# A change to a kernel

A Trainium2 kernel in raw Bass. Each change is traced through the code before it is run; then its result is given, and at the end why.

## The inputs

From the reference program:

~~~python
D_MODEL = 1024
BATCH = 1
SEQ = 1024
DEPTH = 1
DEC_BATCH = 8
DEC_SEQ = 1
PAST_LEN = 4096
PAGE_SIZE = 128
MEM_LEN = 256
CONV_CH = 512
CONV_WIDTH = 31
SWA_HEADS = 8
SWA_KV_HEADS = 2
SWA_GROUP = SWA_HEADS // SWA_KV_HEADS
SWA_HEAD_DIM = 64
WINDOW = 128
BLOCK = WINDOW
SWA_SCALE = SWA_HEAD_DIM ** -0.5
MEM_HEADS = 4
MEM_HEAD_DIM = 128
MEM_SCALE = MEM_HEAD_DIM ** -0.5
REL_BUCKETS = 32
REL_MAX_DIST = 128
PEER_HEADS = 8
PEER_N_KEYS = 128
PEER_N_EXPERTS = PEER_N_KEYS * PEER_N_KEYS
PEER_DK = 128
PEER_DK_HALF = PEER_DK // 2
PEER_TOPK = 16
PEER_BLOCK = 128
N_BRANCH = 3
EPS = 1e-6
NEG_INF = -1e30
W_GLU = 2 * CONV_CH
W_Q = SWA_HEADS * SWA_HEAD_DIM
W_KV = SWA_KV_HEADS * SWA_HEAD_DIM
W_QM = MEM_HEADS * MEM_HEAD_DIM
W_GATE = N_BRANCH * D_MODEL
IN_COLS = W_GLU + W_Q + 2 * W_KV + W_QM + W_GATE
IN_SPLITS = (W_GLU, W_GLU + W_Q, W_GLU + W_Q + W_KV, W_GLU + W_Q + 2 * W_KV, W_GLU + W_Q + 2 * W_KV + W_QM)
~~~

The reference program's inputs, by name, type and shape:

~~~text
x_prompt: float32 [1, 1024, 1024]
x_sample: float32 [8, 1, 1024]
cache_conv: float32 [1, 8, 30, 512]
cache_swa_k: float32 [1, 8, 128, 2, 64]
cache_swa_v: float32 [1, 8, 128, 2, 64]
cache_mem_k: float32 [1, 8, 256, 4, 128]
cache_mem_v: float32 [1, 8, 256, 4, 128]
mem_prompt: float32 [1, 256, 1024]
rel_bias_table: float32 [32, 8]
norm1_g: float32 [1, 1024]
w_in: float32 [1, 1024, 5376]
conv_dw_w: float32 [1, 31, 512]
conv_dw_b: float32 [1, 512]
conv_ln_g: float32 [1, 512]
conv_ln_b: float32 [1, 512]
w_conv_out: float32 [1, 512, 1024]
swa_sinks: float32 [1, 8]
w_swa_out: float32 [1, 512, 1024]
mem_norm_g: float32 [1, 1024]
w_mem_kv: float32 [1, 1024, 1024]
w_mem_out: float32 [1, 512, 1024]
w_out: float32 [1, 1024, 1024]
norm2_g: float32 [1, 1024]
peer_w_q: float32 [1, 1024, 1024]
peer_keys: float32 [1, 8, 2, 128, 64]
peer_w_down: float32 [1, 16384, 1024]
peer_w_up: float32 [1, 16384, 1024]
final_norm_g: float32 [1024]
~~~

## The kernel

This version passes the check below. Parts that the changes do not touch are left out, as marked.

~~~python
from contextlib import ExitStack
import concourse.bass as bass
from concourse import mybir
import math
import numpy as np
ALU = mybir.AluOpType
ACT = mybir.ActivationFunctionType
AX = mybir.AxisListType
F32 = mybir.dt.float32
U32 = mybir.dt.uint32
P = 128
D = 1024
SEQ = 1024
NB = 8
T = SEQ + NB
KD = D // P
# ... lines 17 to 19 left out
CH = 512
# ... lines 21 to 26 left out
MSCALE = 128 ** -0.5
NEG = -1e30
EPS = 1e-6
LINE = 384
HEADS = 8
# ... lines 32 to 37 left out
WRING = 6
# ... lines 39 to 43 left out
def build_kernel(nc, x_prompt, x_sample, xT, memT, w_chunks, w_gates, w_o, w_q, keysT, bias_tab, onehot, sinks_bc,
# ... lines 45 to 47 left out
    scratch_line = nc.dram_tensor("scratch_line", (HEADS, LINE), F32, kind="Internal").ap()
    scratch_vs = nc.dram_tensor("scratch_vs", (NB, P), F32, kind="Internal").ap()
    scratch_x1 = nc.dram_tensor("scratch_x1", (T, D), F32, kind="Internal").ap()
    scratch_xb = nc.dram_tensor("scratch_xb", (NB, D), F32, kind="Internal").ap()
# ... lines 52 to 54 left out
    with ExitStack() as ctx:
        arena = ctx.enter_context(nc.sbuf_tensor("arena", [P, 52100], F32))
        consts = ctx.enter_context(nc.sbuf_tensor("constants", [P, 1000], F32))
        psum = ctx.enter_context(nc.psum_tensor("psum", [P, 8, 512], F32))
        def sem(name):
            return ctx.enter_context(nc.semaphore(name))
        def at(offset, *shape):
            n = math.prod(shape)
            v = arena[:, offset:offset + n]
            names = "abcde"[:len(shape)]
            if len(shape) > 1:
                v = v.rearrange(f"p ({' '.join(names)}) -> p {' '.join(names)}",
                                **{n: s for n, s in zip(names, shape)})
            return v
        ident = consts[:, 0:128]
        ones = consts[:, 128:256]
        eps = consts[:, 256:257]
# ... lines 72 to 78 left out
        hT = at(0, KD, T)
# ... lines 80 to 90 left out
        MG = 32768
        mergedT = at(MG, NT, KD, P)
        mergedS = at(MG + NT * KD * P, KD, NB)
        RG = MG + KD * T
        initialised = sem("initialised")
        loads = sem("loads")
# ... lines 97 to 104 left out
        n_stores = [0]
        def store(eng, dst, src):
            n_stores[0] += 16
            eng.dma_start(dst, src).then_inc(stores, 16)
        sq = at(MG, 2, T)
        sig = at(MG + 2 * T, 2, T)
        mT = at(MG + 4 * T, KD, MEM)
        std = at(RG + WRING * 1024, T)
        stdm = at(RG + WRING * 1024 + T, MEM)
# ... lines 114 to 119 stand in the diff
        h_ready = sem("h_ready")
        chunk_done = sem("chunk_done")
        set_free = [sem("psum_set0_free"), sem("psum_set1_free")]
        sig_ready = sem("sig_ready")
# ... lines 124 to 140 stand in the diff
                    if i >= WRING:
                        sp.wait_ge(chunk_done, i - WRING + 1)
                    sp.dma_start(wr[:, i % WRING], w_chunks[i]).then_inc(w_here[i % WRING], 16)
                store(sp, conv_s[:, 0:HALO - 1, :], cache_conv[:, 1:HALO, :])
                store(sp, k_s[:, 0:WIN - 1, :], cache_k[:, 1:WIN, :])
                store(sp, v_s[:, 0:WIN - 1, :], cache_v[:, 1:WIN, :])
            @block.gpsimd
            def _(pool):
                pool.memset(ident, 0.0).then_inc(initialised, 1)
                pool.memset(ones, 1.0).then_inc(initialised, 1)
                pool.memset(eps, EPS).then_inc(initialised, 1)
                pool.iota(iota16, [[1, TOPK]], base=0, channel_multiplier=0,
                          allow_small_or_imprecise_dtypes=True).then_inc(initialised, 1)
# ... lines 154 to 178 stand in the diff
                        if c >= 2:
                            act.wait_ge(set_free[1], c - 1)
                        act.activation(sig[:, c % 2, :].rearrange("p (g n) -> p g n", g=3), src, ACT.Sigmoid)\
                           .then_inc(sig_ready, 1)
                        act.wait_ge(sig_ready, c + 1)
                        act.sem_inc(set_free[0], 1)
                        continue
                    if kind == "k":
                        act.activation(kN[:, 0, :], psum[:, 6, 0:P], ACT.Copy)
                        act.activation(kN[0:NB, 1, :], psum[0:NB, 6, P:2 * P], ACT.Copy)
                        dst = kT[:, P:P + T].rearrange("p (g n) -> p g n", g=3)
                    elif kind == "v":
                        for b in range(2):
                            act.activation(vN[:, 1 + 4 * b:5 + 4 * b, :],
                                           psum[:, 3 * (i % 2) + b, :].rearrange("p (t n) -> p t n", n=P), ACT.Copy)
# ... lines 194 to 198 left out
                    act.activation(dst, src, ACT.Copy).then_inc(set_free[i % 2], 1)
            @block.tensor
            def _(pe):
                pe.wait_ge(initialised, 5)
                for k in range(2 * KD):
                    pe.wait_ge(squared, k + 1)
                    if k < KD:
                        for g in range(3):
                            mm = pe.matmul(psum[:, g, 0:GC], ones, sq[:, k % 2, g * GC:(g + 1) * GC],
                                           start=(k == 0), stop=(k == KD - 1))
                    else:
                        mm = pe.matmul(psum[:, 3, 0:MEM], ones, sq[:, k % 2, 0:MEM],
# ... lines 211 to 217 stand in the diff
                    s = 3 * (i % 2)
                    for k in range(KD):
                        if i == 0:
                            pe.wait_ge(h_ready, k + 1)
                        first, last = k == 0, k == KD - 1
                        if kind in ("a", "b", "k", "q", "qm"):
                            for g in range(3):
                                mm = pe.matmul(psum[:, s + g, 0:GC], w[:, k, :], hT[:, k, g * GC:(g + 1) * GC],
                                               start=first, stop=last)
                    if kind == "k":
                        for k in range(KD):
                            pe.matmul(psum[:, 6, 0:P], hT[:, k, SEQ - P:SEQ], w[:, k, :],
                                      start=(k == 0), stop=(k == KD - 1))
                        for k in range(KD):
                            mm = pe.matmul(psum[0:NB, 6, P:2 * P], hT[:, k, SEQ:T], w[:, k, :],
                                           start=(k == 0), stop=(k == KD - 1))
                    if kind == "v":
                        for t in range(NT):
                            for k in range(KD):
                                pe.matmul(psum[:, s + t // 4, (t % 4) * P:(t % 4 + 1) * P],
                                          hT[:, k, t * P:(t + 1) * P], w[:, k, :],
                                          start=(k == 0), stop=(k == KD - 1))
                        for k in range(KD):
                            mm = pe.matmul(psum[0:NB, s + 2, 0:P], hT[:, k, SEQ:T], w[:, k, :],
# ... lines 242 to 245 left out
                        for t in range(2):
                            for k in range(KD):
                                mm = pe.matmul(psum[:, s + t, 0:P], mT[:, k, t * P:(t + 1) * P], w[:, k, :],
                                               start=(k == 0), stop=(k == KD - 1))
                    mm.then_inc(chunk_done, 1)
            @block.vector
            def _(dve):
                n = [0]
                def link(ins):
# ... lines 255 to 265 stand in the diff
                                             op0=ALU.mult, op1=ALU.mult).then_inc(h_ready, 1)
                for c in range(NC):
                    dve.wait_ge(chunk_done, 2 * c + 2)
                    dve.wait_ge(sig_ready, c + 1)
                    dve.tensor_tensor(uT[:, c, HALO:HALO + T].rearrange("p (g n) -> p g n", g=3), groups(1),
                                      sig[:, c % 2, :].rearrange("p (g n) -> p g n", g=3), ALU.mult)\
                       .then_inc(set_free[1], 1)
                dve.wait_ge(padded, 3)
                dve.wait_ge(set_free[1], NC)
# ... lines 275 to 299 left out
        with nc.Block() as block:
# ... lines 301 to 335 left out
            def _(act):
# ... lines 337 to 341 left out
                act.activation(lastu[0:HALO], psum[0:HALO, 6, :].rearrange("p (c n) -> p c n", c=NC), ACT.Copy)\
                   .then_inc(u_rows, 1)
                act.activation(lastsu[0:NB], psum[0:NB, 7, :].rearrange("p (c n) -> p c n", c=NC), ACT.Copy)\
                   .then_inc(u_rows, 1)
                for g in range(3):
                    act.wait_ge(lvar, g + 1)
                    act.activation(lnstd[:, g, :], psum[:, 3 + g, 0:GC], ACT.Sqrt, bias=eps, scale=1.0 / CH)\
                       .then_inc(lstd, 1)
                for g in range(3):
                    for c in range(NC):
                        y = yT[:, c, g * GC:(g + 1) * GC]
                        act.wait_ge(lnorm, g * NC + c + 1)
                        act.activation(y, y, ACT.Silu, bias=lnb[:, c:c + 1], scale=lng[:, c:c + 1])\
# ... lines 355 to 362 left out
                store(sp, v_p, vN[:, NT, :])
                store(sp, v_s[:, WIN - 1, :], vN[0:NB, NT + 1, :])
                for t in range(2):
                    store(sp, mk_p[t * P:(t + 1) * P, :], memN[:, t, 0:CH])
                    store(sp, mv_p[t * P:(t + 1) * P, :], memN[:, t, CH:2 * CH])
                sp.wait_ge(stores, n_stores[0])
        WT = 6
        A0 = MG + WT * KD * P
        bias = at(A0, HEADS, 2 * P)
# ... lines 372 to 382 stand in the diff
            return kv_slots[b % KV].rearrange("p (h n) -> p h n", h=NC)
        def ring_values(b):
            return kv_slots[(NB + b) % KV].rearrange("p (t n) -> p t n", t=2)
        ck = at(Q0 + 2048, NB, WIN + 1)
        cv = at(Q0 + 3080, NB, P)
        bias_s = at(Q0 + 4104, 2, WIN + 1)
        csig = at(Q0 + 4362, 2 * P)
        assert Q0 + 4362 + 2 * P <= 52100
        QM = 30400
# ... lines 392 to 397 left out
        pmt = at(QM + 1922, 2, 32)
        flip = at(QM + 1986, P)
        cgw = at(8256, 2, KD + NC, P)
        vlast = at(8256 + 2 * 1536, NB, P)
        GRING = 6
        gw = [cgw[:, i] for i in range(2)] + [at(RG + i * 1536, KD + NC, P) for i in range(GRING - 2)]
        stat = small[:, 0:320]
        units = [("swa", n, h) for n in range(NT) for h in range(2)] + [("mem", n, 0) for n in range(NT)]
        NU = len(units)
# ... lines 407 to 418 stand in the diff
        s_done = sem("scores_done")
        pre_done = sem("maxima_done")
        exp_done = sem("exp_done")
        norm_done = sem("probs_normed")
        t_done = sem("probs_turned")
        tev_done = sem("turned_probs_copied")
        pv_done = sem("pv_done")
        o_done = sem("attention_copied")
        mk_turned = sem("mem_k_turned")
# ... lines 428 to 431 left out
        kv_here = [sem(f"sample_memory{i}_here") for i in range(KV)]
# ... lines 433 to 440 left out
        spv = sem("sample_pv")
        so = sem("sample_attention_copied")
        cgw_here = [sem("conv_gate_weights0_here"), sem("conv_gate_weights1_here")]
        gw_here = [sem(f"gate_weights_here{i}") for i in range(GRING)]
        cpair = sem("conv_pair_done")
        cgate = sem("conv_gate_ready")
        ctaken = sem("conv_pair_taken")
        WG = WT // 2
        assert NU == KD * WG
# ... lines 450 to 467 stand in the diff
                    sp.dma_start(bias_s[c * NB:(c + 1) * NB], src).then_inc(bias_s_here, 16)
                sp.wait_ge(vs_out, 16)
                sp.dma_start(vlast[0:1], scratch_vs.rearrange("(o b) d -> o b d", o=1)).then_inc(smp_in, 16)
                def memory(i):
                    if i < NB:
                        sp.dma_start(ring_keys(i), memkT[i]).then_inc(kv_here[i % KV], 16)
                    else:
                        sp.dma_start(ring_values(i - NB), cache_mv[i - NB].rearrange("(t p) n -> p t n", p=P))\
                          .then_inc(kv_here[i % KV], 16)
# ... lines 477 to 481 left out
                        sp.dma_start(cgw[:, m % 2], w_gates[3 * m]).then_inc(cgw_here[m % 2], 16)
                    if m == KD - 1:
                        sp.wait_ge(norm_done, 2 * NT)
                        for i in range(2, KV):
                            memory(i)
                    if m >= KD:
                        sp.dma_start(gw[m - KD], w_gates[m - KD]).then_inc(gw_here[m - KD], 16)
                for i in range(KV, 2 * NB):
                    sp.wait_ge(kv_used, i - KV + 1)
# ... lines 491 to 498 stand in the diff
                                   pattern=[[1, P]], channel_multiplier=1).then_inc(tab_fill, 1)
                pool.memset(bias0[:, :, 0:P], NEG).then_inc(bias_ready, 1)
                pool.memset(qmask, 0.0).then_inc(masked, 1)
                pool.memset(qmmask, 0.0).then_inc(masked, 1)
                pool.wait_ge(masked, 2)
                for c in range(NC):
                    qm_d = bass.AP(tensor=arena.ap().tensor if callable(arena.ap) else arena, offset=QM + c * NB,
                                   ap=[[52100, P], [33, NB]])
                    pool.tensor_copy(qm_d, qT[:, c, SEQ:T]).then_inc(masked, 1)
                    qmm_d = bass.AP(tensor=arena.ap().tensor if callable(arena.ap) else arena,
                                    offset=QM + 256 + 33 * c * NB, ap=[[52100, P], [33, NB]])
                    pool.tensor_copy(qmm_d, qmT[:, c, SEQ:T]).then_inc(masked, 1)
                pool.wait_ge(smp_in, 48)
# ... lines 512 to 521 stand in the diff
                mm.then_inc(mk_turned, 1)
                pe.wait_ge(bias_here, 16)
                pe.wait_ge(tab_fill, 3)
                for h in range(HEADS):
                    mm = pe.matmul(psum[:, h // 2, (h % 2) * 256:(h % 2) * 256 + 256], flip, flipped[:, h, :],
                                   start=True, stop=True)
                mm.then_inc(unflipped, 1)
                pe.wait_ge(mk_copied, 2)
                pe.wait_ge(bias_ready, 3)
                for s in range(NU + 2):
                    if s < NU:
# ... lines 533 to 538 left out
                        for i in range(4):
                            if kind == "swa":
                                j, c = i // 2, 2 * hf + i % 2
                                rows = slice(64 * j, 64 * j + 64)
                                mm = pe.matmul(S[:, i, :], qT[rows, c, n * P:(n + 1) * P],
                                               kT[rows, n * P:n * P + 2 * P], start=True, stop=True)
                            else:
                                mm = pe.matmul(S[:, i, :], qmT[:, i, n * P:(n + 1) * P], memKT[:, i, :],
                                               start=True, stop=True)
                        mm.then_inc(s_done, 1)
# ... lines 549 to 557 stand in the diff
                            pe.matmul(psum[:, 7, 0:2 * P], cgw[:, m % 2, k, :], hT[:, k, cols],
                                      start=(k == 0), stop=(k == KD - 1))
                        for c in range(NC):
                            mm = pe.matmul(psum[:, 7, 2 * P:4 * P], cgw[:, m % 2, KD + c, :], yT[:, c, cols],
                                           start=(c == 0), stop=(c == NC - 1))
                        mm.then_inc(cpair, 1)
                    if 1 <= s <= NU:
                        u = s - 1
                        pe.wait_ge(norm_done, u + 1)
                        if u >= 1:
# ... lines 568 to 636 left out
            def _(dve):
# ... lines 638 to 642 left out
                dve.wait_ge(unflipped, 1)
                dve.wait_ge(bias_ready, 3)
                for s in range(NU + 1):
# ... lines 646 to 651 left out
                    if s < NU:
# ... lines 653 to 658 left out
                        if kind == "swa":
                            bb = (bias if n else bias0)[:, 4 * hf:4 * hf + 4, :]
# ... lines 661 to 688 left out
                dve.wait_ge(kv_used, NB)
                link(dve.tensor_reduce(mxm[0:32], psum[0:32, 2, 0:MEM], AX.X, ALU.max))
                dve.tensor_scalar(nmm[0:32], mxm[0:32], -MSCALE, None, ALU.mult).then_inc(smax, 1)
                dve.wait_ge(sexp, 2)
                link(dve.tensor_tensor(rss[0:32], rss[0:32], ess[0:32], ALU.add))
                link(dve.reciprocal(rds[0:32], rss[0:32]))
                dve.tensor_tensor(sw, sw, rds[0:32].unsqueeze(2).broadcast_to([32, 2, WIN + 1]), ALU.mult)\
                   .then_inc(snorm, 1)
                link(dve.reciprocal(rdm[0:32], rsm[0:32]))
# ... lines 698 to 706 stand in the diff
                                   psum[:, 4 + t, :].rearrange("p (h n) -> p h n", h=NC), ACT.Copy)\
                       .then_inc(mk_copied, 1)
                act.wait_ge(unflipped, 1)
                turned_back = psum[:, 0:4, :].rearrange("p b (h k) -> p (b h) k", k=2 * P)
                act.activation(bias, turned_back, ACT.Copy).then_inc(bias_ready, 1)
                act.activation(bias0[:, :, P:2 * P], turned_back[:, :, P:2 * P], ACT.Copy).then_inc(bias_ready, 1)
                for s in range(NU + 2):
                    if 1 <= s <= NU:
                        act.wait_ge(cpair, s)
# ... lines 716 to 718 left out
                    if s < NU:
# ... lines 720 to 725 left out
                        for i in range(4):
                            src = prob[:, b, i, :] if kind == "swa" else S[:, i, :]
                            ins = act.activation(prob[:, b, i, :], src, ACT.Exp, bias=nm[:, b, i:i + 1],
                                                 scale=1.0 if kind == "swa" else MSCALE,
                                                 accum_out=rs[:, b, i:i + 1])
                        ins.then_inc(exp_done, 1)
                    if 1 <= s <= NU:
# ... lines 733 to 736 left out
                        act.activation(probT[:, u % 2],
                                       psum[:, 4:6, :].rearrange("p b (i n) -> p (b i) n", n=P), ACT.Copy)\
                           .then_inc(tev_done, 1)
                    if s >= 2:
# ... lines 741 to 749 left out
                        act.activation(dst, src, ACT.Copy).then_inc(o_done, 1)
                act.wait_ge(smax, 1)
                act.activation(ess[0:32], ess[0:32], ACT.Exp)
                for j in range(2):
                    ins = act.activation(ps_[0:32, j, :], ps_[0:32, j, :], ACT.Exp, bias=nms[0:32, j:j + 1],
# ... lines 755 to 757 left out
                act.activation(psm[0:32], psum[0:32, 2, 0:MEM], ACT.Exp, bias=nmm[0:32], scale=MSCALE,
                               accum_out=rsm[0:32]).then_inc(sexp, 1)
                act.wait_ge(sturn, 1)
                act.activation(pst, psum[:, 4, 0:64].rearrange("p (j r) -> p j r", j=2), ACT.Copy).then_inc(scopy, 1)
                act.activation(pmt, psum[:, 4, 64:128].rearrange("p (j r) -> p j r", j=2), ACT.Copy)\
                   .then_inc(scopy, 1)
                act.activation(pslast[0:1], psum[0:1, 5, 0:64].rearrange("p (j r) -> p j r", j=2), ACT.Copy)\
# ... lines 765 to 767 left out
                act.activation(qT[:, :, SEQ:T], psum[:, 6, 0:32].rearrange("p (c b) -> p c b", b=NB), ACT.Copy)\
                   .then_inc(so, 1)
                act.wait_ge(kv_used, 2 * NB)
                act.activation(qmT[:, :, SEQ:T], psum[:, 7, 0:32].rearrange("p (c b) -> p c b", b=NB), ACT.Copy)\
# ... lines 772 to 788 left out
        with nc.Block() as block:
# ... lines 790 to 797 left out
            def _(pe):
                for i, (m, br, g) in enumerate(pairs):
# ... lines 800 to 807 left out
                    for k in range(KD):
                        pe.matmul(psum[:, b, 0:n], w[:, k, :], hT[:, k, cols], start=(k == 0), stop=(k == KD - 1))
# ... lines 810 to 846 left out
        xb = at(0, NT, D)
        wq = at(8192, KD, D)
        keys = at(16384, HEADS, 2 * NKEYS)
        scur = at(18432, HEADS, 2, NKEYS)
        xcur = at(20480, D)
        x1cur = at(21504, D)
        gfb = at(22528, D)
        ybuf = at(23552, D)
# ... lines 855 to 880 left out
        xnext = at(E1 + 3328, D)
        assert E1 + 3328 + D <= MG
        wo = at(RG, KD, D)
        x1s = at(RG + 8192, D)
        xbs = at(RG + 9216, D)
        xin = at(21504, 2, D)
        g2b = at(23552, D)
        rowD = at(MG, DRING, D)
        rowU = at(MG + DRING * D, URING, D)
        R2 = NB * HEADS
        st2 = small[:, 320:352]
        st3 = small[:, 352:400]
        hsum, hrec = st3[:, 0:8], st3[:, 8:16]
# ... lines 894 to 900 stand in the diff
        x1_done = sem("x1_done")
        x1_sq = sem("x1_squared")
        x1_std = sem("x1_std")
        x1_rec = sem("x1_reciprocal")
        xb_done = sem("xb_done")
        wq_here = sem("peer_w_q_here")
        key_zero = sem("key_zero")
        xnext_ready = sem("next_x_copied")
        xT_done = sem("xb_turned")
# ... lines 910 to 955 left out
        def copy_xT(act, r):
            act.activation(xbT[:, :, 0:r], psum[:, 4:6, :].rearrange("p b (k n) -> p (b k) n", n=P)[:, :, 0:r],
                           ACT.Copy).then_inc(xT_copied, 1)
        def copy_q(act, r):
            act.activation(pqT[:, :, 0:r], psum[:, 6:8, :].rearrange("p b (k n) -> p (b k) n", n=P)[:, :, 0:r],
                           ACT.Copy).then_inc(pq_copied, 1)
        def copy_scores(act, dst, r):
            act.activation(dst[0:r].rearrange("p (b h) n -> p b (h n)", b=4), psum[0:r, 4:8, :], ACT.Copy)\
# ... lines 964 to 1008 left out
                            pick[:, h], idN[:, h * TOPK:(h + 1) * TOPK])
        def gates_shift(link):
            link(nc.vector.tensor_tensor(gateN, best, best[:, :, 0:1].broadcast_to(gate_full), ALU.subtract))
        def gates_norm(link):
            link(nc.vector.tensor_reduce(hsum, gateN, AX.X, ALU.add))
            link(nc.vector.reciprocal(hrec, hsum))
            link(nc.vector.tensor_tensor(gateN, gateN, hrec.unsqueeze(2).broadcast_to(gate_full), ALU.mult))
        HALF = SLOTS // 2
        with nc.Block() as block:
# ... lines 1018 to 1024 stand in the diff
                        sp.wait_ge(x1_out[n % 2], 16 * (n // 2))
                        sp.wait_ge(xb_done, n - 1)
                    if n < NT:
# ... lines 1028 to 1034 stand in the diff
                        sp.dma_start(keys[64:128, :, NKEYS:2 * NKEYS], keysT[64:128]).then_inc(wq_here, 16)
                    if 1 <= n:
                        sp.wait_ge(x1_done, n)
                        sp.dma_start(scratch_x1[(n - 1) * P:n * P, :], xin[:, (n - 1) % 2, :])\
                          .then_inc(x1_out[(n - 1) % 2], 16)
                sp.wait_ge(x1_done, NT + 1)
                sp.dma_start(scratch_x1[SEQ:T, :], x1s[0:NB, :]).then_inc(x1_out[0], 16)
                sp.wait_ge(xb_done, NT + 1)
                sp.dma_start(scratch_xb, xbs[0:NB, :]).then_inc(smp_out, 16)
                sp.wait_ge(smp_out, 16)
# ... lines 1045 to 1047 left out
            def _(pool):
# ... lines 1049 to 1052 left out
                for j in range(HALF):
# ... lines 1054 to 1057 left out
                    pool.indirect_dma_start(rowD[:, j % DRING, :], None, w_down,
                                            bass.IndirectOffsetOnAxis(ap=idD[:, j:j + 1], axis=0))\
                        .then_inc(gD[j % DRING], 16)
                pool.wait_ge(sel, 24 * HEADS)
                pool.tensor_copy(idD[:, HALF:], idN[:, HALF:]).then_inc(ids_ready, 1)
            @block.tensor
            def _(pe):
                for n in range(NT + 1):
                    r = tile_rows(n)
                    if n >= 2:
                        pe.wait_ge(x1_done, n - 1)
                    for k in range(KD):
# ... lines 1070 to 1082 stand in the diff
                        pe.wait_ge(xT_copied, 1)
                        for h in range(HEADS):
                            query_head(pe, h, P)
                        pe.wait_ge(pq_copied, 1)
                        score_keys(pe, P)
                pe.wait_ge(xb_done, 2)
                pe.wait_ge(sc_copied, 1)
                turn_x(pe, xb[:, 1, :], P)
                pe.wait_ge(xT_copied, 2)
                for h in range(HEADS):
# ... lines 1093 to 1096 left out
            def _(dve):
                link = linker(dve, 0)
                def residual_and_norm(n):
                    r = tile_rows(n)
                    x1 = xin[:, n % 2, :] if n < NT else x1s[0:NB, :]
                    dst = xb[:, n, :] if n < NT else xbs[0:NB, :]
                    dve.wait_ge(o_mm, n + 1)
                    dve.wait_ge(x_here[n % 2], 16 * (n // 2 + 1))
                    dve.tensor_tensor(x1.rearrange("p (h n) -> p h n", h=2), x1.rearrange("p (h n) -> p h n", h=2),
                                      psum[0:r, 2 * (n % 2):2 * (n % 2) + 2, :], ALU.add).then_inc(x1_done, 1)
                    dve.wait_ge(x1_std, n + 1)
                    dve.reciprocal(st2[0:r, n:n + 1], st2[0:r, n:n + 1]).then_inc(x1_rec, 1)
                    dve.wait_ge(x1_rec, n + 1)
                    dve.scalar_tensor_tensor(out=dst, in0=x1, scalar=st2[0:r, n:n + 1], in1=g2b[0:r, :],
                                             op0=ALU.mult, op1=ALU.mult).then_inc(xb_done, 1)
                def dots_of_block_0(first, last):
                    for j in range(first, last):
                        dve.wait_ge(gD[j % DRING], (j // DRING + 1) * 16)
# ... lines 1115 to 1128 stand in the diff
                    residual_and_norm(n)
                    dots_of_block_0(done[n - 4], done[n - 3])
                    if n < HEADS:
                        block_keys(link, n)
                        block_ids(link, n)
                gates_shift(link)
                dots_of_block_0(done[-1], HALF)
                dve.wait_ge(sel_exp, 1)
                gates_norm(link)
                dve.tensor_copy(gateD, gateN.rearrange("p h k -> p (h k)")).then_inc(gates_moved, 1)
            @block.scalar
            def _(act):
                act.wait_ge(initialised, 5)
                for n in range(NT + 1):
                    r = tile_rows(n)
                    x1 = xin[:, n % 2, :] if n < NT else x1s[0:NB, :]
                    dst = xb[:, n, :] if n < NT else xbs[0:NB, :]
                    s_ = st2[0:r, n:n + 1]
                    act.wait_ge(x1_done, n + 1)
# ... lines 1148 to 1154 stand in the diff
                        copy_xT(act, P)
                        act.wait_ge(pq_done, 1)
                        copy_q(act, P)
                        act.wait_ge(sc_done, 1)
                        copy_scores(act, scur_heads, P)
                act.wait_ge(xT_done, 2)
                copy_xT(act, P)
                act.wait_ge(pq_done, 2)
                copy_q(act, P)
# ... lines 1164 to 1168 left out
        G0 = MG + (DRING + URING) * D
# ... lines 1170 to 1175 left out
        ys = at(G0 + 1024, D)
        ysq = at(G0 + 2048, D)
        acc = at(G0 + 4096, D)
        x1keep = at(G0 + 3072, D)
        xbc = at(0, NB, D)
# ... lines 1181 to 1221 left out
        with nc.Block() as block:
# ... lines 1223 to 1234 left out
            def _(pool):
                def step(it):
                    down, before, select, _, _ = kind(it)
                    last = isinstance(it, int) and it == NT
                    for j in range(LAG if last else SLOTS):
# ... lines 1240 to 1258 left out
                        if has_up(it, j):
                            wait_row_used(pool, it, j)
                            u = (j - LAG) % SLOTS
                            pool.indirect_dma_start(rowU[:, j % URING, :], None, w_up,
                                                    bass.IndirectOffsetOnAxis(ap=idU[:, u:u + 1], axis=0))\
                                .then_inc(gU[j % URING], 16)
                        if down and not begun(it, j):
                            wait_loop(pool, dot_done, it * SLOTS + j - DRING + 1)
                            pool.indirect_dma_start(rowD[:, j % DRING, :], None, w_down,
                                                    bass.IndirectOffsetOnAxis(ap=idD[:, j:j + 1], axis=0))\
                                .then_inc(gD[j % DRING], 16)
                        if last and j == 8:
                            pool.wait_ge(lists_in, 32)
                            for b in range(NB):
                                pool.indirect_dma_start(rowD[:, b, :], None, w_down,
                                                        bass.IndirectOffsetOnAxis(ap=idcols[:, b:b + 1], axis=0))\
                                    .then_inc(gD[b], 16)
                        if last and j == 36:
                            for b in range(NB):
                                pool.wait_ge(sdot, b + 1)
                                pool.indirect_dma_start(rowD[:, b, :], None, w_up,
                                                        bass.IndirectOffsetOnAxis(ap=idcols[:, b:b + 1], axis=0))\
# ... lines 1281 to 1416 left out
            def _(act):
                def squares(n):
# ... lines 1419 to 1421 left out
                    act.activation(msq, msq, ACT.Sqrt, bias=eps, scale=1.0 / D).then_inc(y_std, 1)
                def step(it):
# ... lines 1424 to 1431 left out
                    for j in range(LAG if last else SLOTS):
                        if j == 2 and score and not samples:
                            act.activation(xnext, xb[:, bass.ds(it + 2, 1), :].rearrange("p a d -> p (a d)"),
                                           ACT.Copy).then_inc(xnext_ready, 1)
# ... lines 1436 to 1465 left out
                        if last and j == LAG - 3:
# ... lines 1467 to 1469 left out
                            act.activation(msq[0:NB], msq[0:NB], ACT.Sqrt, bias=eps[0:NB], scale=1.0 / D)\
                               .then_inc(systd, 1)
                        if has_up(it, j):
# ... lines 1473 to 1480 left out
                            act.activation(diag[:, j % 4, :], ident, ACT.Copy, scale=coef[:, u:u + 1])\
                               .then_inc(diag_ready, 1)
                    if select:
                        wait_loop(act, dot_done, (it + 1) * SLOTS)
                        act.activation(xcur, xb[:, bass.ds(it + 1, 1), :].rearrange("p a d -> p (a d)"),
                                       ACT.Copy).then_inc(xcur_here, 1)
# ... lines 1487 to 1547 left out
            def _(sp):
                def fetch_x1(n):
                    wait_loop(sp, y_std, n - 1)
                    sp.dma_start(x1cur, scratch_x1[bass.ds((n - 1) * P, P), :]).then_inc(x1_here, 16)
                def write_block(n):
                    wait_loop(sp, y_ready, n)
                    sp.dma_start(y_prompt[bass.ds((n - 1) * P, P), :], ybuf).then_inc(y_out, 16)
# ... lines 1555 to 1557 left out
                sp.dma_start(gfb, bass.AP(tensor=gf.tensor, offset=gf.offset, ap=[[0, P], [1, D]])).then_inc(gf_here, 16)
# ... lines 1559 to 1580 left out
                for b in range(NB):
                    sp.dma_start(xbc[:, b, :], bass.AP(tensor=scratch_xb.tensor, offset=b * D, ap=[[0, P], [1, D]]))\
# ... lines 1583 to 1591 left out
_NAMES = ["x_prompt", "x_sample", "xT", "memT", "w_chunks", "w_gates", "w_o", "w_q", "keysT", "bias_tab", "onehot",
          "sinks_bc", "sinks_s", "g1", "gm", "g2", "gf", "conv_w", "conv_b", "ln_g", "ln_b", "cacheT", "cache_conv",
          "cache_k", "cache_v", "cache_kT", "memkT", "cache_mv", "w_down", "w_up"]
_OUTS = [((SEQ, D), (1, SEQ, D)), ((NB, D), (NB, 1, D)), ((HALO, CH), (1, 1, HALO, CH)),
# ... lines 1596 to 1598 left out
def bucket_rows():
    oh = np.zeros((33, LINE - 1), np.float32)
    for r in range(LINE - 1):
        dist = 2 * P - 1 - r
        if dist < 0 or dist > WIN:
            oh[32, r] = 1
        elif dist < 16:
            oh[dist, r] = 1
        else:
            oh[min(31, 16 + int(math.log(dist / 16) / math.log(128 / 16) * 16)), r] = 1
    return oh
def lay_out(x_prompt, x_sample, cache_conv, cache_swa_k, cache_swa_v, cache_mem_k, cache_mem_v, mem_prompt,
            rel_bias_table, norm1_g, w_in, conv_dw_w, conv_dw_b, conv_ln_g, conv_ln_b, w_conv_out, swa_sinks,
            w_swa_out, mem_norm_g, w_mem_kv, w_mem_out, w_out, norm2_g, peer_w_q, peer_keys, peer_w_down,
# ... lines 1613 to 1618 left out
    q0, k0 = 2 * CH, 2 * CH + 512
    v0, m0, gate0 = k0 + P, k0 + 2 * P, k0 + 2 * P + 512
    start = {"a": 0, "b": CH, "k": k0, "v": v0, "qm": m0}
    chunks = []
    for kind, c in CHUNKS:
        if kind == "q":
            part = w[:, q0 + q_cols[c]]
        elif kind == "mem":
            part = w_mem_kv[0][:, c * P:(c + 1) * P]
        else:
            part = w[:, start[kind] + c * P:start[kind] + (c + 1) * P]
        chunks.append(slices(part))
    outs = [w_conv_out[0], w_swa_out[0][np.concatenate(q_cols)], w_mem_out[0]]
    gates = []
    for m in range(KD):
        for br in range(3):
            g = slices(w[:, gate0 + br * D + m * P:gate0 + br * D + (m + 1) * P])
# ... lines 1636 to 1638 left out
    return {
        "x_prompt": xp, "x_sample": xs,
        "xT": slices(np.concatenate([xp, xs]).T), "memT": slices(mem_prompt[0].T),
        "w_chunks": np.stack(chunks), "w_gates": np.stack(gates),
        "w_o": slices(w_out[0]), "w_q": slices(peer_w_q[0]),
        "keysT": peer_keys[0].transpose(1, 3, 0, 2).reshape(P, HEADS, NKEYS),
        "bias_tab": rel_bias_table[:, order], "onehot": bucket_rows(),
# ... lines 1646 to 1674 left out
~~~

## The check

Each version is built for the chip and then run in the instruction-level simulator with its race detector on. The run must end, and the outputs must be finite and agree with the reference within bounds. A version can fail by a data race, a semaphore race, a deadlock, NaN or inf, wrong values, a read of memory that it has not written, or a refusal by the build. The simulator fills memory that was never written with NaN and refuses most reads of bytes that still belong to an earlier tile.

## Change 1, to the kernel above

~~~diff
--- before.py
+++ after.py
@@ -114,6 +114,7 @@
         prod = at(RG + WRING * 1024 + T + MEM, NB, TAPS)
         wr = at(RG, WRING, KD, P)
         w_here = [sem(f"weights_here{i}") for i in range(WRING)]
+        parts_here = [sem(f"part{i}_here") for i in range(4)]
         squared = sem("squared")
         summed = sem("summed")
         std_ready = sem("std_ready")
@@ -124,17 +125,36 @@
         dve1 = sem("dve1")
         cache_here = sem("conv_cache_here")
         padded = sem("padded")
+        tab_here = sem("bias_table_here")
+        tab_fill = sem("bias_table_filled")
+        line_mm = sem("line_multiplied")
+        line_ready = sem("line_ready")
+        line_out = sem("line_out")
+        bias_here = sem("flipped_bias_here")
+        flipped = at(48900, HEADS, 2 * P)
+        oh = at(50948, LINE)
+        tab = at(50948 + LINE, HEADS)
+        line = at(50948 + LINE + HEADS, LINE)
         def groups(s):
             return psum[:, 3 * s:3 * s + 3, 0:GC]
         with nc.Block() as block:
             @block.sync
             def _(sp):
+                for i in range(4):
+                    sp.dma_start(hT[:, 2 * i:2 * i + 2, :], xT[:, 2 * i:2 * i + 2, :]).then_inc(parts_here[i], 16)
                 for dst, src in ((mT, memT), (g1s, g1), (gms, gm), (cw, conv_w), (cb, conv_b), (lng, ln_g),
                                  (lnb, ln_b), (sink, sinks_bc), (sink_s[0:32, :], sinks_s)):
                     sp.dma_start(dst, src).then_inc(loads, 16)
-                sp.dma_start(hT[:, 0:4, :], xT[:, 0:4, :]).then_inc(loads, 16)
-                sp.dma_start(hT[:, 4:8, :], xT[:, 4:8, :]).then_inc(loads, 16)
                 for i in range(len(CHUNKS)):
+                    if i == 4:
+                        sp.dma_start(oh[0:33, 0:LINE - 1], onehot).then_inc(tab_here, 16)
+                        sp.dma_start(tab[0:32, :], bias_tab).then_inc(tab_here, 16)
+                    if i == WRING + 3:
+                        sp.wait_ge(line_ready, 1)
+                        sp.dma_start(scratch_line[:, 0:LINE - 1], line[0:HEADS, 0:LINE - 1]).then_inc(line_out, 16)
+                        sp.wait_ge(line_out, 16)
+                        skew = bass.AP(tensor=scratch_line.tensor, offset=0, ap=[[1, P], [LINE, HEADS], [1, 2 * P]])
+                        sp.dma_start(flipped, skew).then_inc(bias_here, 16)
                     if i == WRING:
                         for c in range(NC):
                             sp.dma_start(us[:, c, :, 0:HALO], cacheT[:, c]).then_inc(cache_here, 16)
@@ -154,25 +174,36 @@
                 pool.wait_ge(initialised, 4)
                 pool.affine_select(out=ident, in_=ident, compare_op=ALU.not_equal, fill=1.0, base=0,
                                    pattern=[[-1, P]], channel_multiplier=1).then_inc(initialised, 1)
+                pool.wait_ge(initialised, 5)
+                pool.memset(tab[32:33, :], NEG).then_inc(tab_fill, 1)
+                pool.wait_ge(tab_fill, 1)
                 pool.memset(uT[:, :, 0:HALO], 0.0).then_inc(padded, 1)
                 pool.memset(kT[:, 0:P], 0.0).then_inc(padded, 1)
                 pool.memset(vN[:, 0, :], 0.0).then_inc(padded, 1)
             @block.scalar
             def _(act):
                 act.wait_ge(initialised, 5)
-                act.wait_ge(loads, 16 * 11)
                 for k in range(2 * KD):
+                    if k < KD and k % 2 == 0:
+                        act.wait_ge(parts_here[k // 2], 16)
+                    if k == KD:
+                        act.wait_ge(summed, KD)
+                        act.activation(std.rearrange("p (g n) -> p g n", g=3), groups(0), ACT.Sqrt, bias=eps,
+                                       scale=1.0 / D).then_inc(std_ready, 1)
+                        act.wait_ge(loads, 16 * 9)
                     if k >= 2:
                         act.wait_ge(summed, k - 1)
                     src = hT[:, k, :] if k < KD else mT[:, k - KD, :]
                     act.activation(sq[:, k % 2, 0:src.shape[1]], src, ACT.Square).then_inc(squared, 1)
                 act.wait_ge(summed, 2 * KD)
-                act.activation(std.rearrange("p (g n) -> p g n", g=3), groups(0), ACT.Sqrt, bias=eps,
-                               scale=1.0 / D).then_inc(std_ready, 1)
                 act.activation(stdm, psum[:, 3, 0:MEM], ACT.Sqrt, bias=eps, scale=1.0 / D).then_inc(std_ready, 1)
                 for i, (kind, c) in enumerate(CHUNKS):
                     if kind == "a":
                         continue
+                    if i == 4:
+                        act.wait_ge(line_mm, 1)
+                        act.activation(line[0:HEADS, 0:LINE - 1], psum[0:HEADS, 7, 0:LINE - 1], ACT.Copy)\
+                           .then_inc(line_ready, 1)
                     act.wait_ge(chunk_done, i + 1)
                     src = groups(i % 2)
                     if kind == "b":
@@ -211,7 +242,14 @@
                                        start=(k == KD), stop=(k == 2 * KD - 1))
                     mm.then_inc(summed, 1)
                 for i, (kind, c) in enumerate(CHUNKS):
+                    if i == 3:
+                        pe.wait_ge(tab_here, 32)
+                        pe.wait_ge(tab_fill, 1)
+                        pe.matmul(psum[0:HEADS, 7, 0:LINE - 1], tab[0:33, :], oh[0:33, 0:LINE - 1], start=True, stop=True)\
+                          .then_inc(line_mm, 1)
                     pe.wait_ge(w_here[i % WRING], 16 * (i // WRING + 1))
+                    if i < 2:
+                        pe.wait_ge(std_ready, i + 1)
                     if i >= 2:
                         pe.wait_ge(set_free[i % 2], i // 2)
                     w = wr[:, i % WRING]
@@ -255,11 +293,13 @@
                     n[0] += 1
                     ins.then_inc(dve1, 1)
                     dve.wait_ge(dve1, n[0])
-                dve.wait_ge(std_ready, 2)
+                dve.wait_ge(std_ready, 1)
+                dve.wait_ge(loads, 16 * 9)
                 link(dve.reciprocal(std, std))
                 for k in range(KD):
                     dve.scalar_tensor_tensor(out=hT[:, k, :], in0=hT[:, k, :], scalar=g1s[:, k:k + 1], in1=std,
                                              op0=ALU.mult, op1=ALU.mult).then_inc(h_ready, 1)
+                dve.wait_ge(std_ready, 2)
                 link(dve.reciprocal(stdm, stdm))
                 for k in range(KD):
                     dve.scalar_tensor_tensor(out=mT[:, k, :], in0=mT[:, k, :], scalar=gms[:, k:k + 1], in1=stdm,
@@ -372,11 +412,7 @@
         bias0 = at(A0 + 2048, HEADS, 2 * P)
         prob = at(A0 + 4096, 2, 4, 2 * P)
         probT = at(A0 + 6144, 2, 8, P)
-        flipped = at(A0 + 4096, HEADS, 2 * P)
         Q0 = A0 + 8192
-        oh = at(Q0, LINE)
-        tab = at(Q0 + LINE, HEADS)
-        line = at(Q0 + LINE + HEADS, LINE)
         kv_slots = [at(Q0, CH * 2), at(Q0 + 1024, CH * 2)] + [at(A0 + 1024 * i, CH * 2) for i in range(4)]
         KV = len(kv_slots)
         def ring_keys(b):
@@ -407,12 +443,6 @@
         mx, nm, rs, es, rd = (stat[:, 8 * i:8 * i + 8].rearrange("p (b h) -> p b h", b=2) for i in range(5))
         mxs, nms, rss, ess, rds = (stat[:, 40 + 2 * i:42 + 2 * i] for i in range(5))
         mxm, nmm, rsm, rdm = (stat[:, 50 + i:51 + i] for i in range(4))
-        tab_here = sem("bias_table_here")
-        tab_fill = sem("bias_table_filled")
-        line_mm = sem("line_multiplied")
-        line_ready = sem("line_ready")
-        line_out = sem("line_out")
-        bias_here = sem("flipped_bias_here")
         bias_s_here = sem("sample_bias_here")
         unflipped = sem("bias_unflipped")
         bias_ready = sem("bias_ready")
@@ -450,18 +480,12 @@
         with nc.Block() as block:
             @block.sync
             def _(sp):
-                sp.dma_start(oh[0:33, 0:LINE - 1], onehot).then_inc(tab_here, 16)
-                sp.dma_start(tab[0:32, :], bias_tab).then_inc(tab_here, 16)
                 for m in range(2):
                     sp.dma_start(cgw[:, m], w_gates[3 * m]).then_inc(cgw_here[m], 16)
                 sp.dma_start(scratch_vs, vN[0:NB, NT + 1, :]).then_inc(vs_out, 16)
+                sp.wait_ge(unflipped, 1)
                 sp.dma_start(ck[:, :, 0:WIN], cache_kT).then_inc(smp_in, 16)
                 sp.dma_start(cv, cache_v.rearrange("b w d -> w b d")).then_inc(smp_in, 16)
-                sp.wait_ge(line_ready, 1)
-                sp.dma_start(scratch_line[:, 0:LINE - 1], line[0:HEADS, 0:LINE - 1]).then_inc(line_out, 16)
-                sp.wait_ge(line_out, 16)
-                skew = bass.AP(tensor=scratch_line.tensor, offset=0, ap=[[1, P], [LINE, HEADS], [1, 2 * P]])
-                sp.dma_start(flipped, skew).then_inc(bias_here, 16)
                 for c in range(4):
                     src = bass.AP(tensor=scratch_line.tensor, offset=((c // 2) * 4 + c % 2) * LINE + P - 1,
                                   ap=[[0, NB], [2 * LINE, 2], [1, WIN + 1]])
@@ -491,8 +515,6 @@
                     memory(i)
             @block.gpsimd
             def _(pool):
-                pool.memset(tab[32:33, :], NEG).then_inc(tab_fill, 1)
-                pool.wait_ge(tab_fill, 1)
                 pool.memset(flip, 0.0).then_inc(tab_fill, 1)
                 pool.wait_ge(tab_fill, 2)
                 pool.affine_select(out=flip, in_=flip, compare_op=ALU.not_equal, fill=1.0, base=-(P - 1),
@@ -512,10 +534,6 @@
                 pool.tensor_copy(ck[:, :, WIN], kT[:, P + SEQ:P + T]).then_inc(masked, 1)
             @block.tensor
             def _(pe):
-                pe.wait_ge(tab_here, 32)
-                pe.wait_ge(tab_fill, 1)
-                pe.matmul(psum[0:HEADS, 7, 0:LINE - 1], tab[0:33, :], oh[0:33, 0:LINE - 1], start=True, stop=True)\
-                  .then_inc(line_mm, 1)
                 for t in range(2):
                     for h in range(NC):
                         mm = pe.transpose(psum[:, 4 + t, h * P:(h + 1) * P], memN[:, t, h * P:(h + 1) * P], ident)
@@ -549,9 +567,7 @@
                         m, g = s // WG, s % WG
                         if g == 0:
                             pe.wait_ge(cgw_here[m % 2], 16 * (m // 2 + 1))
-                        if s == 0:
-                            pe.wait_ge(line_ready, 1)
-                        else:
+                        if s:
                             pe.wait_ge(ctaken, s)
                         cols = slice(2 * g * P, 2 * (g + 1) * P)
                         for k in range(KD):
@@ -698,9 +714,6 @@
                 dve.tensor_scalar(psm[0:32], psm[0:32], rdm[0:32], None, ALU.mult).then_inc(snorm, 1)
             @block.scalar
             def _(act):
-                act.wait_ge(line_mm, 1)
-                act.activation(line[0:HEADS, 0:LINE - 1], psum[0:HEADS, 7, 0:LINE - 1], ACT.Copy)\
-                   .then_inc(line_ready, 1)
                 act.wait_ge(mk_turned, 1)
                 for t in range(2):
                     act.activation(memKT[:, :, t * P:(t + 1) * P],
@@ -894,7 +907,6 @@
         msq, mrec = st3[:, 16:17], st3[:, 17:18]
         x1_out = [sem("x1_out0"), sem("x1_out1")]
         x_here = [sem("x_here0"), sem("x_here1")]
-        wo_here = [sem(f"w_out{i}_here") for i in range(4)]
         g2_here = sem("second_gain_here")
         WO_SLICES = ((0, 1), (1, 2), (2, 4), (4, KD))
         o_mm = sem("out_product")
@@ -1018,7 +1030,7 @@
             @block.sync
             def _(sp):
                 for i, (k0, k1) in enumerate(WO_SLICES):
-                    sp.dma_start(wo[:, k0:k1, :], w_o[:, k0:k1, :]).then_inc(wo_here[i], 16)
+                    sp.dma_start(wo[:, k0:k1, :], w_o[:, k0:k1, :]).then_inc(parts_here[i], 16)
                 sp.dma_start(g2b, bass.AP(tensor=g2.tensor, offset=g2.offset, ap=[[0, P], [1, D]])).then_inc(g2_here, 16)
                 for n in range(NT + 1):
                     if n >= 2 and n < NT:
@@ -1028,7 +1040,7 @@
                         sp.dma_start(xin[:, n % 2, :], x_prompt[n * P:(n + 1) * P, :]).then_inc(x_here[n % 2], 16)
                     else:
                         sp.dma_start(x1s[0:NB, :], x_sample).then_inc(x_here[0], 16)
-                    if n == 1:
+                    if n == 0:
                         sp.dma_start(wq, w_q).then_inc(wq_here, 16)
                         sp.wait_ge(key_zero, 1)
                         sp.dma_start(keys[0:64, :, 0:NKEYS], keysT[0:64]).then_inc(wq_here, 16)
@@ -1070,13 +1082,13 @@
                         if n == 0:
                             for i, (k0, _) in enumerate(WO_SLICES):
                                 if k == k0:
-                                    pe.wait_ge(wo_here[i], 16)
+                                    pe.wait_ge(parts_here[i], 32)
                         for h in range(2):
                             mm = pe.matmul(psum[0:r, 2 * (n % 2) + h, :],
                                            mergedT[:, n, k, :] if n < NT else mergedS[:, k, :],
                                            wo[:, k, h * 512:(h + 1) * 512], start=(k == 0), stop=(k == KD - 1))
                     mm.then_inc(o_mm, 1)
-                    if n == 1:
+                    if n == 0:
                         pe.wait_ge(xb_done, 1)
                         turn_x(pe, xb[:, 0, :], P)
                         pe.wait_ge(wq_here, 48)
@@ -1115,14 +1127,13 @@
                         dve.tensor_tensor_reduce(rowD[:, j % DRING, :], rowD[:, j % DRING, :], xcur, 1.0, 0.0,
                                                  ALU.mult, ALU.add, dots[:, j:j + 1]).then_inc(dot_done, 1)
                 dve.wait_ge(g2_here, 16)
-                for n in range(2):
-                    residual_and_norm(n)
+                residual_and_norm(0)
                 dve.wait_ge(sc_copied, 1)
                 for h in range(HEADS // 2):
                     block_keys(link, h)
                     block_ids(link, h)
-                    if h % 2:
-                        residual_and_norm(2 + h // 2)
+                    if h:
+                        residual_and_norm(h)
                 dve.wait_ge(xcur_here, 1)
                 done = [0, 4, 11, 20, 29, 38]
                 for n in range(4, NT + 1):
@@ -1148,7 +1159,7 @@
                     act.activation(dst, x1, ACT.Square, accum_out=s_).then_inc(x1_sq, 1)
                     act.wait_ge(x1_sq, n + 1)
                     act.activation(s_, s_, ACT.Sqrt, bias=eps[0:r], scale=1.0 / D).then_inc(x1_std, 1)
-                    if n == 1:
+                    if n == 0:
                         act.wait_ge(xb_done, 1)
                         act.activation(xcur, xb[:, 0, :], ACT.Copy).then_inc(xcur_here, 1)
                         act.wait_ge(xT_done, 1)
~~~

### Trace

1. The hunks in order.
- Block 1 setup: new `parts_here[0..3]`; six table semaphores and `flipped`, `oh`, `tab`, `line` move here, to arena 48900 and up.
- Block 1 sync: `xT` arrives in four parts ahead of nine `loads` DMAs. The table loads go at i=4; the line store and skewed load go at i=9.
- Block 1 gpsimd: the `tab[32:33]` memset.
- Block 1 scalar: `std` is computed at k=8, and the line copy from bank 7 goes at i=4.
- Block 1 tensor: the line matmul goes into bank 7 at i=3, with `std_ready` waits for i<2.
- Block 1 vector: separate waits for `std` and `stdm`.
- Block 3: the table work is removed, `sp.wait_ge(unflipped, 1)` is added, and the `line_ready` wait before bank 7 is dropped.
- Output block: `wo_here` becomes `parts_here` with count 32; `wq`, the first turn/query/scores and the scalar copies move from n=1 to n=0; DVE order changes.

2. Addresses. RG = 32768+8256 = 41024. `wr` fills 6144 words to 47168, `std` runs to 48200, `stdm` to 48456, `prod` (8*31=248) to 48704. `flipped` is 48900..50948, `oh` ..51332, `tab` ..51340, `line` ..51724, below 52100. Nothing printed in block 1 overlaps. Block 2's layout is left out, so whether it writes 48900..50948 cannot be checked.

3. Loads. The tuple holds mT, g1s, gms, cw, cb, lng, lnb, sink, sink_s: nine DMAs, 144 = `16 * 9`. The two former hT loads account for the old 11. Scalar waits for part k//2 at k=0,2,4,6; part i writes hT slices 2i and 2i+1, so each square reads landed data. mT is first squared at k=8, after `act.wait_ge(loads, 16 * 9)`.

4. Can DVE scale hT in place while something still reads the raw hT? `std_ready` 1 follows `summed` 8, which follows all eight squares and their matmuls. DVE waits for it, and for g1s through `loads`. Closed. `stdm` is read only after `std_ready` 2.

5. Banks around the sums. At k=8 scalar reads banks 0-2, while the tensor engine can only write bank 3. Chunk 0 writes banks 0-2 after `pe.wait_ge(std_ready, 1)`; chunk 1 writes banks 3-5 after `std_ready` 2, when scalar has finished reading bank 3. `sq` reuse: at k=8 `summed` 7 covers the last reader of slot 0, and k=9 waits for 8. No collision, and no cycle: `std_ready` 2 needs `summed` 16, issued before any chunk.

6. Is the scalar line copy skipped? It stands after `if kind == "a": continue`, so i=4 must not be an "a" chunk. CHUNKS is left out, but the consumers give its order. For "b", scalar computes the sigmoid and then increments `set_free[0]`. DVE multiplies `groups(1)` by `sig` after `chunk_done` 2c+2 and increments `set_free[1]`. So the sigmoid's chunk sits in set 0, even i, and "a" in set 1, odd i. With NC=4, i=4 is b of c=2. The copy is issued.

7. Progress of the table chain. Sync issues `oh` and `tab` at i=4 with no earlier wait, since the ring waits begin at i=6. Gpsimd sets `tab_fill` to 1 after `initialised` 5. Tensor at i=3 waits for 32 and 1, writes bank 7 and raises `line_mm`. Scalar handled i=2 on `chunk_done` 3, skips i=3, and at i=4 takes `line_mm`. Sync at i=9 waits for `line_ready`, which needs none of chunk 9's weights. No cycle.

8. Contents and operands. The matmul has K=33: table rows 0..31 by DMA, row 32 by memset, `oh` rows 0..32 by DMA. The output is 383 fp32 = 1532 bytes, inside bank 7. The skewed read reaches 127+255=382 within a line, and 0..382 are written. The DRAM round trip is separated by `sp.wait_ge(line_out, 16)`, as the Trainium skill's DMA page requires between dependent DMAs. Block 1's other printed products use banks 0-6.

9. Block 3 overlaps. Q0 = 38912+8192 = 47104. `ck` is 49152..50184 and `cv` 50184..51208, both inside the new `flipped`/`oh`. Would loading them destroy `flipped` before the unflip matmuls? `sp.wait_ge(unflipped, 1)` stands before both. Ring slot 1 is 48128..49152 and also touches `flipped`; `memory` is defined after that wait in the same sync stream, so its loads come later too. `bias_s` and `csig` overlap only `oh`, `tab` and `line`, whose matmul and DMA reads completed in block 1's waited chain.

10. Does the new `unflipped` wait deadlock? The unflip needs the memory-key turns, `bias_here` (block 1), and `tab_fill` 3. Flip memset makes 2, the select makes 3, unchanged numbers. None needs `ck` or `cv`. The two initial `cgw` loads come ahead of the wait. Gpsimd's `smp_in` 48 wait comes after the flip work. Closed. At s=0 bank 7 has no pending line read, so the dropped `line_ready` wait was only for the copy that moved.

11. `parts_here` reuse: block 1 leaves each at 16, the `wo` slices bring it to 32, and the tensor wait is 32. One increment remains possible for each, so the count is unambiguous.

12. Output block, n=0. Sync: `wo`, `g2b`, xin[0], `wq`, then `key_zero`, keys; `wq_here` totals 48. Tensor: product into banks 0-1, `xb_done` 1, turn, queries, scores in banks 4-7, then product 1 in banks 2-3. DVE does norm(0), which needs scalar's `x1_std` 1; scalar then takes `xb_done` 1 and the copies, reaching `sc_copied`. DVE waits for that with nothing else owed. The producer of `key_zero` is in left-out lines, but sync waited for it before as well.

13. Middle and last trips. DVE runs h=0; h=1 then norm(1); h=2 then norm(2); h=3 then norm(3); then n=4..8. Every n occurs once. norm(1) needs `o_mm` 2, which tensor issues after the scores, and scalar's n=1 pass after the score copy. Tensor n=3 waits for `x1_done` 2, supplied. Sync n=3 waits for `xb_done` 2 and the store of xin[1], supplied before norm(3).

14. Gathers and merged tiles: selection of head 0 now follows only norm(0). `rowD` starts at MG and covers mergedT tiles; the sample path indexes eight `rowD` slots, so DRING is at least 8. Formerly selection of head 0 implied only `o_mm` 2, so after that alone slots 2..7 required a separate wait. Lines 1049-1052 and 1054-1057 are left out. If the gathers wait for head 0's selection alone, and the guard in those lines covers only slots 2 and above, slot 1 could now race: its tile is read by product 1, no longer implied. This stays open, though a general `o_mm` wait would cover it.

15. Weighing. All printed counts, banks and overlaps close. The riskiest new access is `ck`/`cv` over `flipped`, closed by `sp.wait_ge(unflipped, 1)`. Residual doubt is block 2's layout and the gather guard. The forecast is a pass.

Verdict before the run: it passes the check (chance of passing: 82 in 100).

### Result

The version passed the check.

## Why change 1 passed

A near version failed with a data race:

~~~text
RaceCondition: Serialization hazard (Pool instruction with Q7 core 2 writing SBUF partitions 32-47 then Pool instruction with Q7 core 0 writing SBUF partitions 32-47): the earlier instruction is Pool instruction #10 and engine Pool is only synchronized with Pool instructions through #9 when the current instruction issues; two Q7 cores both reading, or both writing, the same 16 SBUF partitions at the same time can corrupt data and hang the Pool engine (seen on trn2 hardware). Make the Pool engine wait for the earlier instruction's completion before it issues the current one.
Earlier instruction:
[cut]
~~~

From that version to this one:

~~~diff
--- before.py
+++ after.py
@@ -175,4 +175,5 @@
                 pool.affine_select(out=ident, in_=ident, compare_op=ALU.not_equal, fill=1.0, base=0,
                                    pattern=[[-1, P]], channel_multiplier=1).then_inc(initialised, 1)
+                pool.wait_ge(initialised, 5)
                 pool.memset(tab[32:33, :], NEG).then_inc(tab_fill, 1)
                 pool.wait_ge(tab_fill, 1)
~~~

The likeliest place to break was the moved `pool.memset(tab[32:33, :], NEG)`. It now follows `pool.affine_select(out=ident, ...)` on the Pool queue. The select writes partitions 0 to 127, so partitions 32-47 belong to core 2. The memset starts at partition 32, so core 0 does it. The bytes differ, but two cores would write the same 16 partitions.

The rule comes from the message: both writing the same 16 partitions at once can corrupt data and hang Pool. The Trainium skill's GPSIMD page adds that consecutive Pool instructions are no barrier between cores.

`pool.wait_ge(initialised, 5)` keeps it right. Three memsets and the iota give 4 and the select gives 5, so the wait covers the select. The near version lacks only this line. Its message names core 2 then core 0 on partitions 32-47, synchronized only through #9. The existing `pool.wait_ge(initialised, 4)` fits #9, so #10 is likely the select; the instruction text is cut.

Afterwards `pool.wait_ge(tab_fill, 1)` orders the memset before the full-height `uT`, `kT` and `vN` memsets. In the earlier kernel the table memset opened the gpsimd stream of a later block, with a block boundary likely separating it from block 1's Pool work.

On a chip. No chip run of this version is shown, and a pass in the simulator leaves that open.

The trace in hindsight. The deciding place was never tested: step 7 records that "Gpsimd sets `tab_fill` to 1 after `initialised` 5" only as progress, and does not ask which cores write partitions 32-47. Step 15 therefore ranks `ck`/`cv` over `flipped` as "the riskiest new access", while the near version shows the Pool pair to be one line from failing. The `unflipped` argument of steps 9 and 10 recounts correctly: 49152..50184 and 50184..51208 lie over 48900..51332.

The pass settles for the checker step 2's doubt about block 2's layout and step 14's about the gather guard; both rested on left-out lines. Step 6 inferred the order of CHUNKS from its consumers, step 12 left `key_zero` to unprinted lines, and the pass contradicts neither.

To carry over. When a Pool compute instruction with a nonzero start partition moves next to full-height Pool work, count the cores from each operand's start partition and check for a completion wait on both sides, even if the bytes do not overlap.
